# A change to a kernel

A Trainium2 kernel in raw Bass. Each change is traced through the code before it is run; then its result is given, and at the end why.

## The inputs

From the reference program:

~~~python
D_MODEL = 1024
BATCH = 1
SEQ = 512
DEPTH = 2
HEAD_DIM = 64
PLE_DIM = 256
GRID_W = 64
ROPE_THETA = 10000.0
RMS_EPS = 1e-6
D_FF = 2816
A_HEADS = 12
A_KV_HEADS = 4
A_GROUP = A_HEADS // A_KV_HEADS
A_RADIUS = 128
B_PAIRS = ((128, 1), (512, 4), (2048, 16))
B_SLOTS = 4
B_HEADS = B_SLOTS * len(B_PAIRS)
C_HEADS = D_MODEL // HEAD_DIM
NA_KH = 8
NA_KW = 16
A_Q = A_HEADS * HEAD_DIM
A_KV = A_KV_HEADS * HEAD_DIM
B_W = B_HEADS * HEAD_DIM
AB_IN = A_Q + 2 * A_KV + 3 * B_W
AB_OUT = A_Q + B_SLOTS * HEAD_DIM
C_IN = 3 * C_HEADS * HEAD_DIM
C_OUT = C_HEADS * HEAD_DIM
N_EVEN = (DEPTH + 1) // 2
N_ODD = DEPTH // 2
NEG_INF = -1e30
DEPTH_2 = 1
EPS = 1e-6
D_MIX = D_MODEL
HG_HEADS = 4
HG_DK = 128
HG_DV = 128
HG_WIDTH = HG_HEADS * HG_DV
HG_CHUNK = 64
NSA_HEADS = 8
NSA_KV_GROUPS = 2
NSA_HD = 64
NSA_WIDTH = NSA_HEADS * NSA_HD
NSA_KV = NSA_KV_GROUPS * NSA_HD
CMP_BLOCK = 32
CMP_STRIDE = 16
CMP_HIDDEN = 256
SEL_BLOCK = 64
N_SEL = 16
WINDOW = 512
Q_BLOCK = 128
TOP_K = 8
def setup_inputs(seed=0):
    out = dict(first_inputs(seed))
    for name, value in second_inputs(seed + 1).items():
        if name != "x":
            out[name + "_2"] = value
    return out
def setup_inputs(seed=0):
    import zlib
    import numpy as np
    out = dict(_drawn_inputs(seed))
    spreads = {}
    factors = {'sink_a': 56.32,
     'norm1_g_2': 2.969,
     'hg_norm_g_2': 16.467,
     'cmp_pos_k_2': 8.0,
     'cmp_b1_k_2': 60.97,
     'cmp_pos_v_2': 14.085,
     'cmp_b1_v_2': 64.0,
     'final_g_2': 7.93,
     'norm2_g_2': 4.7,
     'router_bias_2': 3.366}
    for name, (base, spread) in spreads.items():
        noise = np.random.default_rng([zlib.crc32(name.encode()), seed]).standard_normal(out[name].shape)
        drawn = base * np.exp(spread * noise) if base else spread * noise
        out[name] = __import__('jax').numpy.asarray(drawn.astype(out[name].dtype))
    for name, factor in factors.items():
        out[name] = (out[name] * factor).astype(out[name].dtype)
    return out
~~~

## The kernel

This version passes the check below. Parts that the changes do not touch are left out, as marked.

~~~python
from contextlib import ExitStack, contextmanager
import numpy as np
import concourse.bass as bass
from concourse import mybir
ALU = mybir.AluOpType
ACT = mybir.ActivationFunctionType
AX = mybir.AxisListType
F32 = mybir.dt.float32
F32R = mybir.dt.float32r
I32 = mybir.dt.int32
BF16 = mybir.dt.bfloat16
P = 128
T = 512
TT = T // P
D = 1024
KD = D // P
FF = 2816
NF = FF // P
HD = 64
NEG = -1e30
EPS = 1e-6
UNIT = KD * P
# ... lines 23 to 35 left out
N_PAIRS = [(0, 4), (1, 5), (2, 6), (3, 7)]
NORMS = ["ffn1_0", "mix_0", "ffn2_0", "ple_0", "ffn1_1", "mix_1", "ffn2_1", "ple_1", "norm1", "first", "norm2"]
# ... lines 38 to 62 left out
BASE, CUT = {}, {}
# ... lines 64 to 69 left out
PARTS = ["ffn1_0", "mix_0", "out_ab", "ffn2_0", "ple_0", "ffn1_1", "mix_1", "out_c", "ffn2_1", "ple_1", "norm1", "out_2",
         "norm2"]
PART_AT = {n: KD * k for k, n in enumerate(PARTS)}
# ... lines 73 to 80 left out
        self.eng, self.sem, self.n, self.turn = eng, sem, 0, None
# ... lines 82 to 97 left out
def block_kernel(nc, dr, out, stop_at=None):
    with ExitStack() as ctx:
        def sb(name, n):
            return ctx.enter_context(nc.sbuf_tensor(name, [P, n], F32))
        def sem(name):
            return ctx.enter_context(nc.semaphore(name))
        def tiles(ap, n):
            return ap.rearrange("p (a n) -> p a n", n=n)
        h_buf = sb("h_buf", KD * T)
        with ExitStack() as overlay:
            x_hi_buf, x_lo_buf = (overlay.enter_context(nc.sbuf_tensor(n, [P, KD * T], F32R)) for n in ("x_hi", "x_lo"))
        xn_buf = sb("xn_buf", KD * T)
        mixed_buf = sb("mixed_buf", KD * T)
        stage_buf = sb("stage_buf", 2 * UNIT)
        w_hi_buf, w_lo_buf = (ctx.enter_context(nc.sbuf_tensor(n, [P, 2 * UNIT], F32R)) for n in ("w_hi", "w_lo"))
# ... lines 113 to 118 left out
        mask = sb("mask", 3072)
# ... lines 120 to 127 left out
        std, rstd = stds[:, 0:T], stds[:, T:2 * T]
# ... lines 129 to 132 left out
        mod = sb("mod", 64)
        ps_t = ctx.enter_context(nc.psum_tensor("ps", [P, 8 * T], F32))
        h, xn, mixed = tiles(h_buf[:, :], T), tiles(xn_buf[:, :], T), tiles(mixed_buf[:, :], T)
        x_hi, x_lo = tiles(x_hi_buf[:, :], T), tiles(x_lo_buf[:, :], T)
        xc_hi, xc_lo = (tiles(hid_buf[:, a:a + KD * T], T) for a in (14336, 14336 + KD * T))
        stage, w_hi, w_lo = ([b[:, s * UNIT:(s + 1) * UNIT] for s in range(2)] for b in (stage_buf, w_hi_buf, w_lo_buf))
# ... lines 139 to 141 left out
        ps = tiles(ps_t[:, :], T)
# ... lines 143 to 154 left out
        def col(name):
            a, n = COLS[name]
            return cols[:, a:a + n]
# ... lines 158 to 163 left out
        parted = sem("parted")
        units_done = sem("units_done")
        evac_done = sem("evac_done")
        h_ready = sem("h_ready")
        acc_ready = sem("acc_ready")
# ... lines 169 to 173 left out
        x_hi_ready = sem("x_hi_ready")
        x_ready = sem("x_ready")
# ... lines 176 to 195 left out
        SUM_BANK = {n: 3 if n == "first" else 2 if n in ("ffn1_1", "norm1") else 7 for n in NORMS}
# ... lines 197 to 201 left out
        H_STAGES = ["ffn1_0", "mix_0", "ffn2_0", "ple_0", "ffn1_1", "mix_1", "ffn2_1", "ple_1", "first", "mix_2", "moe"]
        H_AT = {n: KD * (k + 1) for k, n in enumerate(H_STAGES)}
# ... lines 204 to 212 left out
        def plan_ab():
            q, kk = tiles(big[:, 0:12 * T], T), tiles(big[:, 12 * T:20 * T], T)
# ... lines 215 to 217 left out
            for p in range(6):
                for t in range(TT):
                    lo, hi = max(t - 1, 0), min(t + 2, TT)
                    n, a, b = (hi - lo) * P, (lo - t + 1) * P, 2 * (len(units) % 2)
                    units.append(dict(
                        mms=[(b + hf, 0, n, q[rows[hf], p, t * P:t * P + P], kk[rows[hf], p // 3, lo * P:hi * P])
# ... lines 224 to 229 left out
            for p in range(2):
                for t in range(TT):
                    tk = slice(t * P, t * P + P)
                    c0 = [[256 + (4 * g + 2 * p + hf) * HD for g in range(3)] for hf in range(2)]
                    units.append(dict(
                        mms=[(hf, 0, T, q[rows[hf], 6 + p, tk], kk[rows[hf], 2 + p, :]) for hf in range(2)]
# ... lines 236 to 245 left out
        def plan_c():
            q, kk = tiles(big[:, 0:8 * T], T), tiles(big[:, 8 * T:16 * T], T)
            v = tiles(big[:, 16 * T:16 * T + 8 * D], D)
            units = []
            for p in range(8):
                for t in range(TT):
                    lo, b = C_LO[t], 2 * (len(units) % 2)
                    slot = len(units) // 2 % 3
                    units.append(dict(
                        mms=[(b + hf, 0, 256, q[64 * hf:64 * hf + 64, p, t * P:t * P + P], kk[64 * hf:64 * hf + 64, p, lo:lo + 256])
# ... lines 256 to 264 left out
        R_NQ, R_NR, R_KCV, R_KSW = 12 * T, 16 * T, 20 * T, 22 * T
        R_VI = 24 * T
# ... lines 267 to 270 left out
        N_MASK = 1024
# ... lines 272 to 274 left out
        def plan_n():
            q, qr = tiles(big[:, R_NQ:R_NR], T), tiles(big[:, R_NR:R_KCV], T)
            kk = tiles(big[:, R_KSW:R_VI], T)
# ... lines 278 to 280 left out
            for p in range(4):
                for t in range(TT):
                    n, tk = (t + 1) * P, slice(t * P, t * P + P)
                    units.append(dict(
                        mms=[(2 * g + hf, n, qr[rows[hf], p, tk], kk[rows[hf], g, 0:n]) for g in range(2) for hf in range(2)],
                        mask=mask[:, N_MASK + 384 - t * P:N_MASK + 512], n=n, pair=p, t=t, first=t == 0, last=t == TT - 1,
# ... lines 287 to 292 left out
        fo = {n: sem(f"fo_{n}") for n in ("sc_ready", "sc_read", "exps", "pt_ready", "pts_act", "pts_dve", "pv", "out", "rden")}
        at = pairs = 0
# ... lines 295 to 299 left out
        for name, units in (("ab", plan_ab()), ("c", plan_c())):
# ... lines 301 to 310 left out
            FOLDED[name] = dict(units=units, at=at, pairs=pairs, qkv=sem(f"{name}_qkv"))
            at += len(units)
            pairs += units[-1]["pair"] + 1
        att = {n: sem(f"att_{n}") for n in ("mask_in", "qkv", "sc_ready", "sc_read", "exps", "probs", "pt_ready", "pts", "pv", "out",
                                            "c_ready", "c_less", "c_exp", "c_probs")}
        n_units, C_AT, turns_n = plan_n(), 3, 0
        for j, un in enumerate(n_units):
            un["pieces"] = list(range(turns_n, turns_n + un["t"] + 1))
            turns_n += un["t"] + 1
# ... lines 320 to 325 stand in the diff
        n_pt = [pt_buf[:, 0:2048], s_buf[:, 2048:4096]]
        n_neg, n_den = ([small[:, a + 4 * j:a + 4 * j + 4] for j in range(2)] for a in (0, 8))
        n_rden, n_fac = small[:, 16:20], small[:, 24:28]
        c_p, c_pt = mask[:, 1792:2816], sil_buf[:, :]
# ... lines 330 to 344 left out
        hg = {n: sem(f"hg_{n}") for n in ("mask_in", "row", "lbe", "decay", "qk", "mul", "rect", "x_near", "x_far", "x_sb", "pv",
                                          "o_sq", "o_sum", "o_std", "o_gain", "o_out", "q", "k")}
# ... lines 347 to 372 left out
        o_out = [sem(f"o_out{s}") for s in range(2)]
        EARLY, MIDDLE, LATE = (0, 1, 2, 3), (4, 5), (6, 7)
        row_in = [sem(f"row_in{k}") for k in EARLY + MIDDLE]
        fin = {n: sem(f"fin_{n}") for n in ("first", "row", "part", "mm", "sum", "std", "y")}
# ... lines 377 to 395 left out
        row = {(t, 0): sh_tok[:, t, :] for t in range(TT)}
# ... lines 397 to 404 left out
        before, iota_t = mask[:, 0:P], mask[:, P:P + T]
# ... lines 406 to 418 left out
        def u(phase):
            return BASE[phase][0]
# ... lines 421 to 681 left out
        def _(pe):
# ... lines 683 to 693 left out
            def keep_clock(bank, n, add=False):
                z = zeros[:, :].bitcast(BF16)
                for _ in range(n):
                    nc.tensor.matmul(ps[:, bank, 0:2 * P], z[:, 0:P], z[:, 0:2 * P], start=not add, stop=not add)
# ... lines 698 to 707 left out
            def spread_factor(name):
                if name == "ffn1_0":
                    pe.wait_ge(consts_in, 48)
                pe.wait_ge(factor, FACTOR_AT[name] + 1)
                token_rows(SUM_BANK[name], inv_first if name == "first" else inv_tok).then_inc(factor, 1)
# ... lines 713 to 742 left out
            def three(o, a_hi, a_lo, b_hi, b_lo, start, stop):
                nc.tensor.matmul(o, a_hi, b_hi, start=start, stop=False)
                nc.tensor.matmul(o, a_hi, b_lo, start=False, stop=False)
                return nc.tensor.matmul(o, a_lo, b_hi, start=False, stop=stop)
# ... lines 747 to 836 left out
            def token_major(phase):
                U = BASE[phase][0]
                for c, ch in enumerate(CHUNKS[phase]):
                    width, deep, first = ch["width"], ch["deep"], ch["first"]
                    hi, lo = (xc_hi, xc_lo) if ch["by_class"] else (x_hi, x_lo)
# ... lines 842 to 848 left out
                    for n in range(ch["units"]):
                        s = (first + n) % 2
                        pe.wait_ge(parted, CUT[phase] + first + n + 1)
                        wh, wl = (tiles(w[s][:, 0:deep * width], width) for w in (w_hi, w_lo))
# ... lines 853 to 878 left out
            def ffn(st):
# ... lines 880 to 883 left out
                with turns(KD // 2) as i:
                    for j in range(6):
# ... lines 886 to 889 left out
                        wh, wl = tiles(w_hi[j % 2], P), tiles(w_lo[j % 2], P)
# ... lines 891 to 896 left out
            def folded(name):
                a = FOLDED[name]
                units, at, evacuated = a["units"], a["at"], {"act": fo["pts_act"], "dve": fo["pts_dve"]}
# ... lines 900 to 914 left out
                def turn(j):
                    un = units[j]
                    pe.wait_ge(fo["exps"], 2 * (at + j + 1))
                    for k, _, _, c0, c1 in un["pieces"]:
                        bank_free(k)
                        for c in range(c0, c1):
                            hf, at_s, _ = un["chunks"][c]
# ... lines 922 to 974 left out
            def head_rows(hd):
                pe.wait_ge(factor, FACTOR_AT[f"head{hd}"] + 1)
                if hd in (1, 2):
                    pe.wait_ge(hg["o_out"], hd)
                token_rows(7 if hd == 3 else 6, hg_inv[hd]).then_inc(factor, 1)
            def gated():
                units = n_units
                pe.wait_ge(att["qkv"], 1)
                pe.wait_ge(hg["x_sb"], 8)
                def turn(k, srcs):
                    if k >= 2:
                        pe.wait_ge(att["pts"], k - 1)
# ... lines 987 to 998 stand in the diff
                    if i == 1:
                        pe.wait_ge(hg["o_std"], 4)
                        pe.wait_ge(hg["o_out"], 3)
                        for un in units:
                            for hf, q, kk, c in un["cmp"]:
                                last = nc.tensor.matmul(ps[:, 6 + hf, c:c + 32], q, kk, start=True, stop=True)
                        last.then_inc(att["c_ready"], 1)
# ... lines 1006 to 1020 stand in the diff
                                turn(c_pieces[hf], [c_p[:, T * hf + p * P:T * hf + p * P + P] for p in range(4)])
                    if i >= 3:
                        j = i - 3
                        un = units[j]
                        pe.wait_ge(att["pts"], un["pieces"][-1] + 1)
                        if un["first"] and un["pair"] >= 2:
                            pe.wait_ge(att["out"], un["pair"] - 1)
                        elif un["first"]:
                            pe.wait_ge(*((att["c_less"], 1) if un["pair"] == 0 else (hg["o_out"], 4)))
# ... lines 1030 to 1032 left out
                        for c, (hf, _, v) in enumerate(un["chunks"]):
                            last = nc.tensor.matmul(ps[64 * hf:64 * hf + 64, b, un["t"] * P:un["t"] * P + P], v,
                                                    n_pt[j % 2][:, c * P:c * P + P], start=(un["first"] and c < 2), stop=False)
                        if un["last"]:
                            for t in range(TT):
                                for hf in range(2):
                                    a = T * hf + un["pair"] * P
# ... lines 1040 to 1045 stand in the diff
                    if i == 0:
                        pe.wait_ge(evac_done, u("tok_2") + 2 + CHUNKS["tok_2"][0]["units"])
                    elif i == 16:
                        pe.wait_ge(evac_done, u("tok_2") + 2 + 8)
# ... lines 1050 to 1055 left out
                def scores(i):
# ... lines 1057 to 1063 left out
                    for t in range(TT):
# ... lines 1065 to 1067 left out
                        else:
                            half = 1 << (r - 1)
                            for a in range(0, P, 2 * half):
                                ks, qs = (slice(t * P + a + d, t * P + a + d + half) for d in (0, half))
                                last = nc.tensor.matmul(o[a:a + half, qs], hg_kw[:, hd, ks], hg_qw[:, hd, qs], start=True, stop=True)
                    last.then_inc(hg["qk"], 1)
                def near(hd):
                    pe.wait_ge(hg["q"], hg_at(7, hd))
                    pe.wait_ge(hg["k"], hg_at(7, hd))
                    if hd == 0:
                        pe.wait_ge(evac_done, u("tok_2") + 2 + 8)
# ... lines 1079 to 1252 left out
            def gate_up(s, n, js=range(2)):
                pe.wait_ge(bk["xt"], n + 1)
                for j in js:
                    pe.wait_ge(raw_parted[j], n + 1)
                    wh, wl = tiles(raw_hi[j], T), tiles(raw_lo[j], T)
# ... lines 1258 to 1272 left out
            def routed():
# ... lines 1274 to 1280 left out
                def down(s, i, last=False):
# ... lines 1282 to 1284 left out
                    wh, wl = (tiles(last_hi, D), tiles(last_lo, D)) if last else (tiles(raw_hi[2], D), tiles(raw_lo[2], D))
# ... lines 1286 to 1333 left out
            for st in STAGES:
                if st.startswith("ffn"):
                    ffn(st)
                elif st.startswith("ple"):
# ... lines 1338 to 1341 left out
                    pe.wait_ge(evac_done, U + 2)
                    for s in range(2):
                        pe.wait_ge(parted, CUT[f"pp_{l}"] + s + 1)
                        wh, wl = tiles(w_hi[s], T), tiles(w_lo[s], T)
                        for m in range(4):
# ... lines 1347 to 1350 left out
                            last.then_inc(units_done if m == 3 else p_step, 1)
# ... lines 1352 to 1358 left out
                elif st == "mix_1":
                    dense("in_c", st)
# ... lines 1361 to 1363 left out
                    dense("out_c", "out_c")
                elif st == "mix_2":
                    pe.wait_ge(evac_done, u("in_2") + 1)
                    weighted_sum()
                    spread_factor("norm1")
                    dense("in_2", "norm1")
                    norm_sum("first")
# ... lines 1371 to 1378 stand in the diff
                    router()
                    token_major_tokens()
                    U = u("shared")
                    pe.wait_ge(evac_done, U + 2)
# ... lines 1383 to 1401 left out
        def _(act):
# ... lines 1403 to 1405 left out
            def upper(phase, turn, step, j, n=UNIT):
                U = BASE[phase][0] + j
                s = U % 2
                act.wait_ge(loaded[s], turn * (8 * step) + 16 * (U // 2 + 1))
                if U >= 2:
                    act.wait_ge(units_done, turn * step + (U - 1))
                nc.scalar.activation(w_hi[s][:, 0:n], stage[s][:, 0:n], ACT.Copy).then_inc(upper_done, 1)
            def weights(phase, work=None, lead=None, beside=0, hook=None):
                each_unit(act, phase, upper, work, lead, beside, hook)
# ... lines 1415 to 1433 left out
            def weighted_squares(ks):
                for k in ks:
                    act.wait_ge(h_ready, H_AT["ple_1"] - KD + k + 1)
                    if k < 2:
                        act.wait_ge(sq_used, TILE_N["norm1"] + k - 1)
                    nc.scalar.activation(sq_tiles[k], h[:, k, :], ACT.Square, scale=both_gains[:, k:k + 1]).then_inc(sq_ready, 1)
            def raw_operand(name, m):
# ... lines 1441 to 1446 left out
                nc.scalar.activation(o, a, ACT.Copy, scale=g).then_inc(x_hi_ready, 1)
            def root_table():
                link(nc.scalar.activation(std[:, 0:1], eps[:, 0:1], ACT.Sqrt))
            def norm(name, part=True, shift=None):
# ... lines 1451 to 1455 left out
                    act.wait_ge(sum_ready, SUM_N[name] + 1)
                o, a = (std_tok, ps[:, SUM_BANK[name], 0:TT]) if name in BY_TOKEN else (std[:, :], ps[:, SUM_BANK[name], :])
                nc.scalar.activation(o, a, ACT.Sqrt, bias=eps_2 if name == "norm1" else eps[:, 0:1], scale=1.0 / D).then_inc(std_ready, 1)
# ... lines 1459 to 1468 stand in the diff
            def second_operand(l):
                act.wait_ge(units_done, u(f"gu_{l}_1"))
                for m in range(KD):
                    act.wait_ge(h_ready, H_AT[f"mix_{l}"] - KD + m + 1)
                    raw_operand(f"ffn2_{l}", m)
            def ffn(st):
                l, k = st[-1], int(st[3]) - 1
                U = u(f"gu_{l}_{k}")
                norm(st, part=False)
                def work(i, j):
                    if j == 0:
                        act.wait_ge(evac_done, i * 2 + (U + 3))
                        nc.scalar.activation(sil[:, 0, :], tmp[:, 1, :], ACT.Silu).then_inc(sil_ready, 1)
                    else:
                        act.wait_ge(mul_ready, i + (HID_AT[st] + 1))
                        nc.scalar.activation(hid_buf[:, bass.ds(i * T, T)], tmp[:, 0, :], ACT.Copy).then_inc(hid_hi_ready, 1)
                weights(f"gu_{l}_{k}", work)
                if st == "ffn1_0":
                    nc.scalar.activation(mod[:, 56:64], col("c"), ACT.Silu).then_inc(ada["c"], 1)
                def next_operand(i, j):
                    if j % 3 == 2:
                        act.wait_ge(h_ready, i * 2 + (H_AT[st] - KD + j // 3 + 1))
                        raw_operand(AFTER[st], i * 2 + j // 3)
                weights(f"down_{l}_{k}", next_operand)
            def folded(name):
                a = FOLDED[name]
                units, at = a["units"], a["at"]
# ... lines 1496 to 1533 left out
            def gated():
                units = n_units
                def evacuate(k, o):
                    act.wait_ge(att["pt_ready"], k + 1)
                    nc.scalar.activation(o, ps[:, 4 + k % 2, :], ACT.Copy).then_inc(att["pts"], 1)
                for i in range(len(units) + 2):
# ... lines 1540 to 1548 left out
                    if i < len(units):
# ... lines 1550 to 1552 left out
                        for g in range(2):
                            for hf in range(2):
                                k = 2 * g + hf
                                act.wait_ge(att["sc_read"], 4 * i + k + 1)
                                p = n_s[i % 3][:, T * k:T * k + n]
                                nc.scalar.activation(p, p, ACT.Exp, scale=-1.0, bias=n_neg[i % 2][:, k:k + 1],
                                                     accum_out=n_den[i % 2][:, k:k + 1]).then_inc(att["exps"], 1)
# ... lines 1560 to 1565 stand in the diff
                link(nc.scalar.activation(z, z, ACT.Sigmoid))
                act.wait_ge(hg["lbe"], 3)
                f = tiles(z, T)
                for hd in range(4):
                    last = nc.scalar.activation(f[:, hd, :], f[:, hd, :], ACT.Identity, scale=small[:, 84 + hd:85 + hd],
                                                bias=small[:, 80 + hd:81 + hd])
                last.then_inc(hg["decay"], 1)
            def sigmoids():
                gt = big[:, R_GATE:R_GATE + TT * 24]
                act.wait_ge(evac_done, u("tok_2") + 2 + 8)
                link(nc.scalar.activation(gt, gt, ACT.Sigmoid))
                act.wait_ge(cm["step"], 1)
                nc.scalar.activation(cm_t, cm_t, ACT.Sigmoid, scale=GELU_C).then_inc(cm["step"], 1)
            def hgrn():
                def rectangles(p):
                    for i in range(16 * p + 10, 16 * p + 16):
                        r, hd = hg_step(i)
                        half = 1 << (r - 1)
# ... lines 1584 to 1589 left out
                def near(hd):
# ... lines 1591 to 1593 left out
                    nc.scalar.activation(tiles(hg_far[hd % 2], P)[:, 0:6:5, :],
                                         tiles(ps[:, 3, 256 * (hd % 2):256 * (hd % 2) + 256], P), ACT.Copy).then_inc(hg["x_sb"], 1)
                def far(hd):
                    act.wait_ge(hg["x_far"], hd + 1)
                    nc.scalar.activation(hg_far[hd % 2][:, P:P + T], ps[:, 0 if hd == 3 else 2, :], ACT.Copy).then_inc(hg["x_sb"], 1)
# ... lines 1599 to 1633 left out
            for st in STAGES:
# ... lines 1635 to 1685 left out
                elif st == "mix_2":
                    weighted_squares(range(4, KD))
                    act.wait_ge(sq_used, TILE_N["norm1"] + 6)
                    nc.scalar.activation(sum_row, ps[0:1, 3, :], ACT.Copy).then_inc(hg["row"], 1)
                    norm("norm1", shift=mod[:, 0:8])
                    weights("in_2")
# ... lines 1692 to 1694 left out
                    hgrn_gates()
                    weights("tok_2")
                    hgrn()
# ... lines 1698 to 1707 stand in the diff
                        b = 2 + 2 * (t % 2)
                        nc.scalar.activation(x_tok[:, t, :], ps_t[:, b * T:b * T + D], ACT.Copy).then_inc(tab["xt_sb"], 1)
                    root_table()
# ... lines 1711 to 1715 left out
                    for k in range(KD):
                        act.wait_ge(xn_ready, XN_AT["norm2"] + k + 1)
                        nc.scalar.activation(xn[:, k, :], xn[:, k, :], ACT.Identity, bias=mod[:, 24 + k:25 + k]
                                             ).then_inc(x_hi_ready, 1)
                    act.wait_ge(tab["tok_ps"], 1)
                    nc.scalar.activation(g2_row, ps_t[:, 0:D], ACT.Copy).then_inc(tab["tok_sb"], 1)
                    act.wait_ge(tab["tok_ps"], 2)
                    nc.scalar.activation(fin_row, ps_t[:, 2 * T:2 * T + D], ACT.Copy).then_inc(tab["tok_sb"], 1)
# ... lines 1724 to 1730 left out
                    act.wait_ge(units_done, U + 2)
# ... lines 1732 to 1734 left out
                    def raw_part(s, j, landed, n=None):
# ... lines 1736 to 1738 left out
                        nc.scalar.activation(raw_hi[j], raw[s][j], ACT.Copy).then_inc(raw_upper[j], 1)
# ... lines 1740 to 1782 left out
                    def weights(ts):
                        for t in ts:
                            for j, k in enumerate(PE_ROWS):
                                n = t * TOP_K + k
                                last = nc.scalar.activation(eye_w[4 * t + j], eye[:, :], ACT.Copy, scale=slot_w[:, n:n + 1])
                        last.then_inc(tab["scaled"], 1)
# ... lines 1789 to 1806 left out
        def _(pool):
# ... lines 1808 to 1817 left out
            def weights(phase):
                each_unit(pool, phase, lower)
            def hgrn():
                def key(r, hd):
                    first, _ = hg_halves(hg_kw[:, hd, :], 1 << (r - 1))
# ... lines 1823 to 1916 left out
        def _(dve):
# ... lines 1918 to 1922 left out
            def clear_squares():
                link(nc.vector.memset(acc[:, :], 0.0))
            def add_square(hm):
                link(nc.vector.tensor_tensor(sq[:, 0, :], hm, hm, ALU.mult))
                link(nc.vector.tensor_tensor(acc[:, :], acc[:, :], sq[:, 0, :], ALU.add))
# ... lines 1928 to 1938 left out
            def raw_operand(name, m):
                if isinstance(m, int):
                    o, hi, a, g = x_lo[:, m, :], x_hi[:, m, :], h[:, m, :], col(f"g_{name}")[:, m:m + 1]
                else:
                    o, hi, a = (b[:, bass.ds(m * T, T)] for b in (x_lo_buf, x_hi_buf, h_buf))
                    g = col(f"g_{name}")[:, bass.ds(m, 1)]
                hi = hi.bitcast(F32)
                if name == "mix_1":
                    o, hi, a = o.rearrange("p (c r) -> p c r", r=8), hi.rearrange("p (c r) -> p c r", r=8), by_column(a)
                nc.vector.scalar_tensor_tensor(out=o, in0=a, scalar=g, in1=hi, op0=ALU.mult, op1=ALU.subtract).then_inc(x_ready, 1)
# ... lines 1949 to 1951 left out
            def scale(name):
# ... lines 1953 to 1957 left out
                o, a = rstd[:, :], std[:, :]
# ... lines 1959 to 1961 left out
            def columns(name):
                n = SPREAD[name]
                dve.wait_ge(rcol_ps, n + 1)
# ... lines 1965 to 1972 stand in the diff
                        ins = nc.vector.tensor_tensor(x_lo[:, k, :], mixed[:, k, :], hi, ALU.subtract)
                    else:
                        ins = nc.vector.scalar_tensor_tensor(out=x_lo[:, k, :], in0=mixed[:, k, :], scalar=shift[:, k:k + 1],
                                                             in1=hi, op0=ALU.add, op1=ALU.subtract)
                    ins.then_inc(x_ready, 1)
# ... lines 1978 to 1988 left out
            def residual(phase, name, factor, per=1, bank=0):
                U, n = BASE[phase]
                clear_squares()
                if phase == "down_0_0":
                    dve.wait_ge(ada["c"], 1)
                with link.loop(KD // 2, 4) as i:
                    for s in range(2):
                        if phase in ADA_PART:
                            for k in range(4 * s, 4 * s + 4):
                                ada_half(ADA_PART[phase], i, k)
                        dve.wait_ge(units_done, i * (2 * per) + (U + per * (s + 1)))
                        m = i * 2 + s
                        hm = h_buf[:, bass.ds(m * T, T)]
                        f = factor if isinstance(factor, float) else factor[:, bass.ds(m, 1)]
                        nc.vector.scalar_tensor_tensor(out=hm, in0=ps[:, bank + s, :], scalar=f, in1=hm,
                                                       op0=ALU.mult, op1=ALU.add).then_inc(h_ready, 1)
                        dve.wait_ge(h_ready, i * 2 + (H_AT[name] - KD + s + 1))
                        dve.sem_inc(evac_done, per)
                        add_square(hm)
                        if name in AFTER:
                            dve.wait_ge(x_hi_ready, i * 2 + (PART_AT[AFTER[name]] + s + 1))
                            raw_operand(AFTER[name], m)
                dve.sem_inc(acc_ready, 1)
# ... lines 2012 to 2091 left out
                        ins = nc.vector.tensor_tensor(d[:, :, ch["col"]:ch["col"] + width], ps[:, b:b + 4, 0:width], r, ALU.mult)
                    link(ins)
                    dve.sem_inc(evac_done, ch["units"])
            def folded(name):
                a = FOLDED[name]
                units, at = a["units"], a["at"]
# ... lines 2098 to 2100 left out
                for i in range(len(units) + 5):
                    if i < len(units):
# ... lines 2103 to 2110 left out
                        for g in range(parts):
                            for hf in range(2):
# ... lines 2113 to 2117 left out
                                last = nc.vector.tensor_tensor_reduce(
                                    out=scores_of(name, i, hf)[:, at_s:at_s + n], in0=ps[:, b, c:c + n], in1=add,
                                    scale=-1.0, scalar=least, op0=ALU.add, op1=ALU.min, accum_out=nm)
# ... lines 2121 to 2155 left out
            def gated():
# ... lines 2157 to 2182 left out
                for i in range(len(units) + 4):
                    if i < len(units):
                        un = units[i]
                        if i >= 3:
                            dve.wait_ge(att["pt_ready"], units[i - 3]["pieces"][-1] + 1)
                        for g in range(2):
                            if i == 0 and g == 1:
                                hgrn_head_out(2)
                                hgrn_inverse(3)
                            for hf in range(2):
# ... lines 2193 to 2202 stand in the diff
                        j = i - 1
                        un = units[j]
                        dve.wait_ge(att["exps"], 4 * j + 4)
                        link(nc.vector.reciprocal(n_rden, n_den[j % 2]))
                        gt = gates[:, un["t"], :].rearrange("p (h c) -> p h c", h=2)[:, :, 3 * un["pair"] + 1:3 * un["pair"] + 3]
                        link(nc.vector.tensor_tensor(n_fac.rearrange("p (g h) -> p h g", h=2), n_rden.rearrange("p (g h) -> p h g", h=2),
                                                     gt, ALU.mult))
                        for k in range(4):
# ... lines 2211 to 2216 stand in the diff
                        nc.vector.tensor_copy(mixed[:, 4 + un["pair"], :], ps[:, 6 + un["pair"] % 2, :]).then_inc(att["out"], 1)
            def compress_blocks():
                for kv in range(2):
                    pe_c = col("pe_k" if kv == 0 else "pe_v")
                    src = big[:, R_KCV + kv * T:R_KCV + (kv + 1) * T]
                    for g in range(2):
                        for par in range(2):
                            for half in range(2):
                                r = slice(64 * g, 64 * g + 64)
                                blk = (acc[:, 0:496] if kv == 1 and half == 0 else sq_buf[:, T:T + 496] if kv == 1 else
# ... lines 2227 to 2233 left out
            def compress_gelu():
                dve.wait_ge(units_done, u("cmp") + 8)
# ... lines 2236 to 2239 left out
                dve.sem_inc(evac_done, 8)
# ... lines 2241 to 2244 left out
                link(nc.vector.memset(big[:, R_VCMP:R_VCMP + 8 * HD], 0.0))
# ... lines 2246 to 2248 left out
            def compress_heads():
                dve.wait_ge(cm["step"], 4)
                nc.vector.tensor_copy(kcmp[:, 0:N_CMP], ps[:, 7, 256:256 + N_CMP])
                for t in range(TT):
# ... lines 2253 to 2263 stand in the diff
                m = small[:, 72:76]
                link(nc.vector.tensor_tensor(m, lg[:, 0:4], lg[:, 4:8], ALU.max))
# ... lines 2266 to 2297 left out
            def hgrn():
                dve.wait_ge(hg["mask_in"], 16)
                def query(r, hd):
                    _, second = hg_halves(hg_qw[:, hd, :], 1 << (r - 1))
# ... lines 2302 to 2552 left out
            for st in STAGES:
# ... lines 2554 to 2614 left out
                elif st == "mix_2":
# ... lines 2616 to 2632 left out
                    dve.sem_inc(acc_ready, 1)
                    U = u("in_2") + 12
                    for k in range(4):
                        dve.wait_ge(units_done, U + k + 1)
                        src = ps[:, k % 2, :]
                        nc.vector.tensor_scalar(big[:, R_NQ + k * T:R_NQ + (k + 1) * T], src, HD ** -0.5, None, ALU.mult)
                        link(rope_tile(src, big[:, R_NR + k * T:R_NR + (k + 1) * T], HD ** -0.5))
                        dve.sem_inc(evac_done, 1)
# ... lines 2641 to 2645 left out
                    compress_blocks()
                    token_units("tok_2", 0, 1, R_VI, T)
                    hgrn_decays()
# ... lines 2649 to 2657 stand in the diff
                    tables()
                    routed()
                    combine()
def _units(w, width=P):
    k, n = w.shape
    return np.ascontiguousarray(w.reshape(k // P, P, n // width, width).transpose(2, 1, 0, 3)).reshape(
        n // width, P, (k // P) * width)
def _chunks(phase, w):
    out = np.zeros((8, P, UNIT), np.float32)
# ... lines 2667 to 2675 left out
def _constants():
    q, kk = np.arange(P)[:, None], np.arange(896)[None, :]
# ... lines 2678 to 2699 left out
    for lv in range(7):
        half = 64 >> lv
# ... lines 2702 to 2715 left out
def _lay_out(i):
# ... lines 2717 to 2742 left out
    for t, lo in enumerate((0, 64, 192, 256)):
        qp, kp = 128 * t + np.arange(P)[:, None], lo + np.arange(256)[None, :]
        bias.append(np.where(c["mask_c"][t] == 0, rpb[:, kp % 8 - qp % 8 + 7, 63 - qp // 8 + kp // 8], np.float32(NEG)))
    a["rpb"] = np.stack(bias, axis=1).reshape(8, 2, 2, 2, P, 256).transpose(0, 2, 4, 3, 1, 5).reshape(16, P, D)
    a["ada"] = _units(f("w_ada_2")[0], T).reshape(12, P, 4, UNIT).transpose(0, 2, 1, 3).reshape(48, P, UNIT)
    order_n = [x for p in N_PAIRS for x in p]
    hq, hf, hi, hgt, nq, kc, vc, ks, vs, kw, vw, ng = np.split(
        f("w_in_2")[0], np.cumsum([512] * 5 + [128] * 6).tolist(), axis=1)
    a["in_2"] = _units(np.concatenate([hq, hf, hgt, _heads(nq, order_n), kc, vc, ks, kw], axis=1))
    a["tok_2"] = _chunks("tok_2", np.concatenate([hi, vs, vw, ng], axis=1))
# ... lines 2753 to 2759 stand in the diff
    a["exp_gu"] = gu.reshape(N_EXP, KD, P, 2 * EXP_H).transpose(0, 2, 1, 3).reshape(N_EXP, P, -1)
    a["exp_dn"] = dn.reshape(N_EXP, 2, P, D).transpose(0, 2, 1, 3).reshape(N_EXP, P, -1)
    gains = {"ffn1": "norm_ffn1", "mix": "norm_mix", "ffn2": "norm_ffn2", "ple": "norm_ple"}
    parts = []
    for n in NORMS + ["final"]:
        if n[-2] == "_":
# ... lines 2766 to 2791 left out
~~~

## The check

Each version is built for the chip and then run in the instruction-level simulator with its race detector on. The run must end, and the outputs must be finite and agree with the reference within bounds. A version can fail by a data race, a semaphore race, a deadlock, NaN or inf, wrong values, a read of memory that it has not written, or a refusal by the build. The simulator fills memory that was never written with NaN and refuses most reads of bytes that still belong to an earlier tile.

## Change 1, to the kernel above

~~~diff
--- before.py
+++ after.py
@@ -320,6 +320,9 @@
             if j == C_AT:
                 c_pieces = [turns_n, turns_n + 1]
                 turns_n += 2
+        half = {n: sem(f"half_{n}") for n in ("ps", "read")}
+        HALF_AT = 3
+        out_hi = tiles(hid_buf[:, 0:KD * T], T)
         es_ready = sem("es_ready")
         spread_at = [un["spread"][0] for f in FOLDED.values() for un in f["units"] if un["last"]]
         n_s = [xn_buf[:, 0:2048], xn_buf[:, 2048:4096], s_buf[:, 0:2048]]
@@ -987,12 +990,15 @@
                     for c, src in enumerate(srcs):
                         last = nc.tensor.transpose(ps[:, 4 + k % 2, c * P:c * P + P], src, eye[:, :])
                     last.then_inc(att["pt_ready"], 1)
+                def score(i, k):
+                    _, n, q, kk = units[i]["mms"][k]
+                    if 4 * i + k >= 3:
+                        pe.wait_ge(att["sc_read"], 4 * i + k - 2)
+                    nc.tensor.matmul(ps[:, (4 * i + k) % 3, 0:n], q, kk, start=True, stop=True).then_inc(att["sc_ready"], 1)
                 for i in range(len(units) + 3):
                     if i < len(units):
-                        for k, (b, n, q, kk) in enumerate(units[i]["mms"]):
-                            if i > 0:
-                                pe.wait_ge(att["sc_read"], 4 * i + k - 3)
-                            nc.tensor.matmul(ps[:, b, 0:n], q, kk, start=True, stop=True).then_inc(att["sc_ready"], 1)
+                        for k in range(3):
+                            score(i, k)
                     if i == 0:
                         head_sum(3)
                         head_rows(2)
@@ -1006,15 +1012,22 @@
                     if i == 2:
                         pe.wait_ge(att["c_less"], 1)
                         head_rows(3)
+                        spread_factor("first")
+                    if i < 2:
+                        score(i, 3)
+                    if i >= HALF_AT:
+                        first_half(i - HALF_AT)
                     if 2 <= i <= len(units) + 1:
                         j = i - 2
                         un = units[j]
                         if j == 2:
                             pe.wait_ge(att["pts"], un["pieces"][0] - 1)
-                            keep_clock(4 + un["pieces"][0] % 2, 24)
+                            keep_clock(4 + un["pieces"][0] % 2, 12)
                         pe.wait_ge(att["probs"], j + 1)
                         for m, k in enumerate(un["pieces"]):
                             turn(k, [n_s[j % 3][:, a:a + P] for _, a, _ in un["chunks"][4 * m:4 * m + 4]])
+                            if i < len(units) and m == min(1, un["t"]):
+                                score(i, 3)
                         if j == C_AT:
                             pe.wait_ge(att["c_probs"], 1)
                             for hf in range(2):
@@ -1040,6 +1053,37 @@
                                     last = nc.tensor.matmul(ps[64 * hf:64 * hf + 64, b, t * P:t * P + P], vcmp[:, 2 * t + hf, :],
                                                             c_pt[:, a:a + P], start=False, stop=(t == TT - 1))
                         last.then_inc(att["pv"], 1)
+            def out_weights(n):
+                pe.wait_ge(parted, CUT["out_2"] + n + 1)
+                return (tiles(w[n % 2], P) for w in (w_hi, w_lo))
+            def first_half(n):
+                m, at = n // 2, PART_AT["out_2"]
+                if n % 2 == 0:
+                    pe.wait_ge(half["read"], m + 1)
+                wh, wl = out_weights(m // 2)
+                for k in (2 * (n % 2), 2 * (n % 2) + 1):
+                    pe.wait_ge(x_ready, at + k + 1)
+                    c = 4 * (m % 2) + k
+                    last = three(ps[:, 3, :], wh[:, c, :], wl[:, c, :], out_hi[:, k, :], x_lo[:, k, :], k == 0, k == 3)
+                if n % 2 == 1:
+                    last.then_inc(units_done if m % 2 else half["ps"], 1)
+            def second_half():
+                at = PART_AT["out_2"]
+                pe.wait_ge(att["sc_read"], 4 * len(n_units))
+                for n in range(4):
+                    wh, wl = out_weights(4 + n)
+                    for ks in (range(4, 7), range(7, 8)) if n == 0 else (range(4, 8),):
+                        for m in (2 * n, 2 * n + 1):
+                            if m == 3:
+                                pe.wait_ge(half["read"], KD + 1)
+                            elif m >= 4:
+                                pe.wait_ge(h_ready, H_AT["mix_2"] - KD + m - 3)
+                            for k in ks:
+                                pe.wait_ge(x_ready, at + k + 1)
+                                c = 4 * (m % 2) + k - 4
+                                last = three(ps[:, m % 4, :], wh[:, c, :], wl[:, c, :], out_hi[:, k, :], x_lo[:, k, :], k == 4, k == 7)
+                            if k == 7:
+                                last.then_inc(units_done if m % 2 else half["ps"], 1)
             def hgrn():
                 q, v = tiles(big[:, R_HQ:R_HF], T), tiles(big[:, R_VI:R_VSW], T)
                 def bank_waits(i):
@@ -1371,8 +1415,7 @@
                     token_major("tok_2")
                     hgrn()
                     gated()
-                    spread_factor("first")
-                    dense("out_2", "out_2")
+                    second_half()
                 elif st == "moe":
                     token_major_h()
                     rows_of_gains()
@@ -1459,10 +1502,10 @@
                 if part:
                     for k in range(KD):
                         operand(k, xn_ready, XN_AT[name] + k + 1, shift=shift)
-            def operand(k, *ready, shift=None):
+            def operand(k, *ready, shift=None, hi=x_hi):
                 act.wait_ge(*ready)
                 if shift is None:
-                    ins = nc.scalar.activation(x_hi[:, k, :], mixed[:, k, :], ACT.Copy)
+                    ins = nc.scalar.activation(hi[:, k, :], mixed[:, k, :], ACT.Copy)
                 else:
                     ins = nc.scalar.activation(x_hi[:, k, :], mixed[:, k, :], ACT.Identity, bias=shift[:, k:k + 1])
                 ins.then_inc(x_hi_ready, 1)
@@ -1560,6 +1603,13 @@
                     if i == 3:
                         act.wait_ge(att["c_less"], 2)
                         nc.scalar.activation(c_p, c_p, ACT.Exp).then_inc(att["c_exp"], 1)
+                    if i in (1, 2):
+                        operand(i + 1, hg["o_out"], i + 2, hi=out_hi)
+                    if i in (7, 12, 16):
+                        upper("out_2", 0, 2, {7: 2, 12: 3, 16: 4}[i])
+                    if i in (9, 13, 17):
+                        p = (i - 9) // 4
+                        operand(4 + p, att["out"], p + 1, hi=out_hi)
             def hgrn_gates():
                 z = big[:, R_HF:R_HG]
                 act.wait_ge(evac_done, u("in_2") + 2 + 12)
@@ -1698,10 +1748,13 @@
                     upper("out_2", 0, 2, 0)
                     roots(3)
                     upper("out_2", 0, 2, 1)
+                    for k in range(2):
+                        operand(k, hg["o_out"], k + 1, hi=out_hi)
                     gated()
-                    for k in range(KD):
-                        operand(k, *((hg["o_out"], k + 1) if k < 4 else (att["out"], k - 3)))
-                    weights("out_2")
+                    upper("out_2", 0, 2, 5)
+                    operand(7, att["out"], 4, hi=out_hi)
+                    upper("out_2", 0, 2, 6)
+                    upper("out_2", 0, 2, 7)
                 elif st == "moe":
                     def h_tokens(t):
                         act.wait_ge(tab["xt_ps"], t + 1)
@@ -1965,8 +2018,8 @@
                 w = TT if name == "mix_1" else 2 * TT
                 link(nc.vector.tensor_copy(small[:, 424:424 + w], ps[:, 2, 0:w]))
                 dve.sem_inc(rcol_ready, 1)
-            def operand(name, shift=None):
-                for k in range(KD):
+            def operand(name, shift=None, ks=range(KD), x_hi=x_hi):
+                for k in ks:
                     dve.wait_ge(x_hi_ready, PART_AT[name] + k + 1)
                     hi = x_hi[:, k, :].bitcast(F32)
                     if shift is None:
@@ -2193,10 +2246,13 @@
                                 k, n = 2 * g + hf, un["n"]
                                 dve.wait_ge(att["sc_ready"], 4 * i + k + 1)
                                 nc.vector.tensor_tensor_reduce(
-                                    out=n_s[i % 3][:, T * k:T * k + n], in0=ps[:, k, 0:n], in1=un["mask"], scale=-1.0, scalar=3e38,
+                                    out=n_s[i % 3][:, T * k:T * k + n], in0=ps[:, (4 * i + k) % 3, 0:n], in1=un["mask"], scale=-1.0, scalar=3e38,
                                     op0=ALU.add, op1=ALU.min, accum_out=n_neg[i % 2][:, k:k + 1]).then_inc(att["sc_read"], 1)
                     if i == 2:
                         hgrn_head_out(3)
+                        first_rows()
+                    if i >= HALF_AT + 1 and (i - HALF_AT) % 2 == 1 and i <= HALF_AT + 2 * KD:
+                        add_half((i - HALF_AT - 1) // 2)
                     for step in {1: (0,), 3: (1,), 4: (2, 3)}.get(i, ()):
                         compressed(step)
                     if 1 <= i <= len(units):
@@ -2211,6 +2267,14 @@
                             p = n_s[j % 3][:, T * k:T * k + un["n"]]
                             ins = nc.vector.tensor_scalar(p, p, n_fac[:, k:k + 1], None, ALU.mult)
                         ins.then_inc(att["probs"], 1)
+                    if i in (1, 2, 3):
+                        operand("out_2", x_hi=out_hi, ks={1: (0, 1), 2: (2,), 3: (3,)}[i])
+                    if i >= HALF_AT and (i - HALF_AT) % 2 == 0 and i < HALF_AT + 2 * KD:
+                        first_norm((i - HALF_AT) // 2)
+                    if i == 5:
+                        clear_squares()
+                    if i in (10, 14, 18):
+                        operand("out_2", x_hi=out_hi, ks=(4 + (i - 10) // 4,))
                     if i >= 4 and units[i - 4]["last"]:
                         un = units[i - 4]
                         dve.wait_ge(att["pv"], i - 3)
@@ -2253,11 +2317,33 @@
                     r = slice(32 * t, 32 * t + N_CMP)
                     ins = nc.vector.tensor_copy(vcmp[r, 2 * t:2 * t + 2, :], tiles(ps[r, 7, 320:320 + 2 * HD], HD))
                 link(ins)
-            def first_norm():
+            def first_rows():
                 dve.wait_ge(factor, FACTOR_AT["first"] + 2)
-                for k in range(KD):
-                    nc.vector.scalar_tensor_tensor(out=h[:, k, :], in0=h[:, k, :], scalar=col("g_first")[:, k:k + 1],
-                                                   in1=ps[:, SUM_BANK["first"], :], op0=ALU.mult, op1=ALU.mult).then_inc(h_ready, 1)
+                nc.vector.tensor_copy(rstd[:, :], ps[:, SUM_BANK["first"], :]).then_inc(half["read"], 1)
+            def first_norm(k):
+                dve.wait_ge(half["read"], 1)
+                nc.vector.scalar_tensor_tensor(out=h[:, k, :], in0=h[:, k, :], scalar=col("g_first")[:, k:k + 1],
+                                               in1=rstd[:, :], op0=ALU.mult, op1=ALU.mult).then_inc(h_ready, 1)
+            def out_tile(n):
+                if n % 2 == 0:
+                    dve.wait_ge(half["ps"], n // 2 + 1)
+                else:
+                    dve.wait_ge(units_done, u("out_2") + n // 2 + 1)
+            def add_half(m):
+                out_tile(m)
+                dve.wait_ge(h_ready, H_AT["first"] - KD + m + 1)
+                nc.vector.scalar_tensor_tensor(out=h[:, m, :], in0=ps[:, 3, :], scalar=mod[:, 16 + m:17 + m], in1=h[:, m, :],
+                                               op0=ALU.mult, op1=ALU.add).then_inc(half["read"], 1)
+            def add_rest():
+                for m in range(KD):
+                    out_tile(KD + m)
+                    dve.wait_ge(half["read"], m + 2)
+                    nc.vector.scalar_tensor_tensor(out=h[:, m, :], in0=ps[:, m % 4, :], scalar=mod[:, 16 + m:17 + m], in1=h[:, m, :],
+                                                   op0=ALU.mult, op1=ALU.add).then_inc(h_ready, 1)
+                    dve.wait_ge(h_ready, H_AT["mix_2"] - KD + m + 1)
+                    add_square(h[:, m, :])
+                dve.sem_inc(evac_done, KD)
+                dve.sem_inc(acc_ready, 1)
             def hgrn_bounds():
                 lbs = small[:, 64:72]
                 lg = col("lb")
@@ -2649,9 +2735,8 @@
                     token_units("tok_2", 1, 1, R_VSW, 256)
                     hgrn()
                     gated()
-                    operand("out_2")
-                    first_norm()
-                    residual("out_2", st, mod[:, 16:24])
+                    operand("out_2", x_hi=out_hi, ks=(7,))
+                    add_rest()
                 elif st == "moe":
                     norm("norm2", xn)
                     router()
@@ -2753,7 +2838,8 @@
     a["cmp"] = np.stack([x for n in ("k", "v") for x in
                          f(f"cmp_w1_{n}_2")[0].reshape(4, 4, P, 256).transpose(0, 2, 1, 3).reshape(4, P, UNIT)])
     w = f("w_out_2")[0]
-    a["out_2"] = _units(np.concatenate([w[:512]] + [w[512 + x * HD:512 + (x + 1) * HD] for x in order_n], axis=0))
+    w = np.concatenate([w[:512]] + [w[512 + x * HD:512 + (x + 1) * HD] for x in order_n], axis=0)
+    a["out_2"] = np.ascontiguousarray(w.reshape(2, 4, P, 4, 2, P).transpose(0, 3, 2, 4, 1, 5)).reshape(8, P, UNIT)
     down = f("w_sh_dn_2")[0].reshape(2, P, 2, 512).transpose(2, 1, 0, 3).reshape(2, P, 1024)
     a["shared"] = np.concatenate([_units(f("w_sh_gu_2")[0]), down], axis=0)
     gu, dn = f("w_exp_gu_2")[0], f("w_exp_dn_2")[0]
~~~

### Trace

1. Hunks in diff order.
 - Setup: two semaphores `half_ps` and `half_read`, `HALF_AT = 3`, and `out_hi` on `hid_buf[:, 0:4096]`.
 - PE `gated`: scores rotate over banks 0 to 2, and the fourth score is issued later. `spread_factor("first")` moves to i=2, `first_half` is added and `keep_clock` is shortened.
 - PE new functions: `first_half` in bank 3, and `second_half` in banks 0 to 3.
 - PE `mix_2`: the dense call is removed.
 - ACT: `operand` gains `hi`; operands and `upper` calls go inside and around `gated`.
 - DVE: `operand` gains `ks` and `x_hi`; score reads use the rotated bank. `first_rows`, `first_norm(k)`, `add_half`, `add_rest` and an early `clear_squares` are added.
 - Host: `out_2` is laid out as (half, column group, p, 2 m, 4 k, P).

2. Score banks. Score s=4i+k writes bank s%3 after `sc_read >= s-2`, which means score s-3, the last user of that bank, has been read. DVE reads `(4 * i + k) % 3`. For s=3: bank 0, wait 1. For s=63: bank 0, wait 61. The first three have no wait, but `hg["x_sb"], 8` precedes them and covers the ACT copies from banks 0, 2 and 3. Writer and reader agree.

3. Does the late fourth score deadlock?
 - At i=0 PE issues s=0..2, the head work, then s=3. DVE reads k=0,1, then `hgrn_head_out(2)`, which needs `head_rows(2)`, issued before s=3. `hgrn_inverse(3)` follows, and then k=2,3.
 - At i=1 the fourth score follows the compressed scores. Those need `o_out` 3, produced in DVE trip 0.
 - At i=2 it follows the first turn of unit 0, which needs `probs` 1 from DVE trip 1. `c_less` 1 is attributed to `compressed(0)` in DVE trip 1; that body is left out.
 - At i=9 the turns are of unit 7 (t=3, four pieces). The score is issued after piece 1 and needs `sc_read` 37, which is only score 36. `turn(k)` waits `pts >= k-1`, so pieces 0 and 1 need only evacuations of earlier pieces. ACT may therefore take the exps or the evacuations first, and no cycle arises.

4. Bank 3. The fourth score no longer uses it. At i=2 `token_rows` writes it; `first_rows` copies it to `rstd` and sets `half_read` to 1. `first_half(0)` at i=3 waits for 1. For m, the even half waits `m + 1`, and `add_half(m)` raises the count to m+2. For m=7, n=14 at PE i=17 waits 8, given by `add_half(6)` at DVE i=16. `second_half` waits `KD + 1` = 9 before m=3. Reads and writes of the bank are ordered.

5. Does `first_rows` at i=2 wait on something later? It needs `FACTOR_AT["first"] + 2`, which is PE's increment after `head_rows(3)`. The producer of `inv_first` and its +1 is left out. In the printed old code PE also reached this wait after `head_rows(3)`, and no printed DVE line between `hgrn_inverse(3)` and the old `first_norm` makes it, but helper bodies such as `compressed` are not printed. PE finishes matmuls in program order by the Trainium skill's TensorE page, so the two factor increments keep their order.

6. DVE counts. `first_norm` runs at i=3,5,..,17 for k=0..7; `add_half` at i=4,6,..,18 for m=0..7; the loop reaches 19. `add_half(m)` waits the matching `h_ready`, given one trip earlier. PE reaches `first_half(2m+1)` at i=4+2m, before the turn that releases that trip's fourth score. PE's range ends at 18, giving n=15. The last trip fits.

7. Completion counts. Odd m raises `units_done` and even m raises `half_ps`: four each in each half. `out_tile(8+m)` asks `half_ps` 5..8 or `units_done` u+5..u+8. `units_done` still totals 8, and `add_rest` adds 8 to `evac_done` and 1 to `acc_ready`, as `residual` did. `h_ready` receives eight from `first_norm` and then eight from `add_rest`.

8. Weights. `upper` j=2 at ACT i=7 waits `units_done` u+1, which is m=1, n=3, PE i=6. j=3 at 12 needs m=3 (PE i=10); j=4 at 16 needs m=5 (i=14). PE consumes unit 2 at i=11 and unit 3 at i=15. Unit 5 needs m=7 at PE i=18, after ACT's last gated trip, with no return dependency. Unit 6 needs unit 4, which needs operand 7, issued by ACT before unit 6. No cycle. The Pool loop and the loads are left out.

9. Host layout. Rows split as half, k, p; columns as group, m%2, j. A unit's column index is 4*(m%2)+k, matching `c` in both halves. In `second_half`, `k - 4` gives the right chunk.

10. Operands. `x_hi` and `x_lo` are allocated in an overlay that closes before `xn_buf` and `mixed_buf`, so `x_hi` would share bytes with the `n_s` score buffers in `xn_buf`. Is that why `out_hi` differs? It avoids precisely that overwrite. `x_lo[k]` shares bytes with `mixed[k]` and is written only after `x_hi_ready`, after ACT's read. ACT writes operands 0..7 in order, and DVE's `ks` follow in the same order. Operand 3 waits `o_out` 4, from DVE trip 2. Operands 4, 5, 6 wait `att["out"]` 1, 2, 3, raised at DVE i=7, 11, 15; ACT takes them at 9, 13, 17.

11. Does `out_hi` overwrite live data? `R_NQ` is 12*T, and `in_2` places q, f and gate first, so if `big` is `hid_buf`, columns 0 to 8T would be the hgrn q and f. ACT writes tiles 0 and 1 after `roots(3)`, which should follow `head_sum(3)` on PE, issued after PE's hgrn call. Queries, keys and values of `gated` lie at 12T and above. The exact R_H* offsets and any expert prefetch into that range are left out.

12. `rstd` must live from i=2 to 17. No printed gated line writes it; `compressed` is left out. `clear_squares` at i=5 follows the last `compressed` step, and `add_square` is the next printed user of `acc`.

13. `second_half`: `sc_read` 64 frees banks 0 to 2. Groups m=0 and m=1 interleave only in separate banks, so neither clears the other's written-bits. For m≥4 the wait `h_ready` at m-3 of `mix_2` covers the read of bank m%4. The final `k == 7` test uses the loop variable correctly on both passes for n=0.

14. Names and legality. `half` as a semaphore dictionary is shadowed only inside functions that assign their own local. `out_hi` has the dtype of `xc_hi`, already used as matmul input. The DVE updates have at most one PSUM input. Two more semaphores are small growth.

15. Weighing. No printed line fails. The riskiest new access is `out_hi` over `hid_buf`, closed as far as shown by the hgrn chain through `roots(3)` and `o_out`; next is bank 3, closed by `half["read"]`. Remaining doubt lies in left-out aliases (`rstd`, prefetch targets, the source of the `first` factor). The forecast is a pass.

Verdict before the run: it passes the check (chance of passing: 73 in 100).

### Result

The version passed the check. It also gave the right result on a Trainium2 chip.

## Why change 1 passed

A near version failed with a data race:

~~~text
RaceCondition: Single-core race (core 0)
WRITE(x_hi) without proper synchronization with prior op WRITE(xn_buf) which is DVE instruction #1467, but this WRITE is only synchronized with DVE instructions through #1465.
Prior Instruction I-13072 : DVE TENSOR_TENSOR_REDUCE_ADD_MIN wait:S[att_sc_ready]>=1 out=[dt.float32@xn_buf_set:[[4096, 128], [1, 128]], dt.float32@small_set:[[512, 128], [1, 1]]] in=[dt.float32@ps_set:[[4096, 128], [1, 128]], dt.float32@mask_set+1408:[[3072, 128], [1, 128]], 300000000000000000000000000000000000000, -1] isa_opcode=174 verify=True op_name=TENSOR_TENSOR_REDUCE_ADD_MIN rd1_en=True subdim=0 shape=CustomDveShape.TTSS imm2=0.0 row=1 perf_max=0 stateful=False 
[cut]
~~~

From that version to this one (the hunks that bear on the fault; 6 others are left out):

~~~diff
--- before.py
+++ after.py
@@ -323,4 +323,5 @@
         half = {n: sem(f"half_{n}") for n in ("ps", "read")}
         HALF_AT = 3
+        out_hi = tiles(hid_buf[:, 0:KD * T], T)
         es_ready = sem("es_ready")
         spread_at = [un["spread"][0] for f in FOLDED.values() for un in f["units"] if un["last"]]
@@ -1502,8 +1503,8 @@
                     for k in range(KD):
                         operand(k, xn_ready, XN_AT[name] + k + 1, shift=shift)
-            def operand(k, *ready, shift=None):
+            def operand(k, *ready, shift=None, hi=x_hi):
                 act.wait_ge(*ready)
                 if shift is None:
-                    ins = nc.scalar.activation(x_hi[:, k, :], mixed[:, k, :], ACT.Copy)
+                    ins = nc.scalar.activation(hi[:, k, :], mixed[:, k, :], ACT.Copy)
                 else:
                     ins = nc.scalar.activation(x_hi[:, k, :], mixed[:, k, :], ACT.Identity, bias=shift[:, k:k + 1])
@@ -1604,10 +1605,10 @@
                         nc.scalar.activation(c_p, c_p, ACT.Exp).then_inc(att["c_exp"], 1)
                     if i in (1, 2):
-                        operand(i + 1, hg["o_out"], i + 2)
+                        operand(i + 1, hg["o_out"], i + 2, hi=out_hi)
                     if i in (7, 12, 16):
                         upper("out_2", 0, 2, {7: 2, 12: 3, 16: 4}[i])
                     if i in (9, 13, 17):
                         p = (i - 9) // 4
-                        operand(4 + p, att["out"], p + 1)
+                        operand(4 + p, att["out"], p + 1, hi=out_hi)
             def hgrn_gates():
                 z = big[:, R_HF:R_HG]
@@ -1749,8 +1750,8 @@
                     upper("out_2", 0, 2, 1)
                     for k in range(2):
-                        operand(k, hg["o_out"], k + 1)
+                        operand(k, hg["o_out"], k + 1, hi=out_hi)
                     gated()
                     upper("out_2", 0, 2, 5)
-                    operand(7, att["out"], 4)
+                    operand(7, att["out"], 4, hi=out_hi)
                     upper("out_2", 0, 2, 6)
                     upper("out_2", 0, 2, 7)
~~~

The easiest place to break was the destination of the early high operands. `x_hi` is allocated in an overlay that closes before `xn_buf` is allocated. The message's x_hi/xn_buf pair shows that the two share bytes. `n_s[0]` and `n_s[1]` lie in `xn_buf` and hold scores throughout `gated()`.

The near version wrote `x_hi` from `operand(k, hg["o_out"], k + 1)` before ACT's `gated()`. Its prior write is the k=0 score of unit 0: it waits `att_sc_ready>=1` and fills columns 0 to 127 of `xn_buf`. Tile 0 of `x_hi` covers columns 0 to 511, so the unordered write is likely `operand(0, ...)`; the message cut does not print it. `o_out` 1 is raised before the score writes and so does not cover them; ACT was synchronized only through DVE #1465, not #1467.

`out_hi = tiles(hid_buf[:, 0:KD * T], T)` moves these writes to another buffer, with ACT, DVE and PE all redirected.

In the original kernel the `x_hi` writes came after ACT's `gated()`, whose `att["sc_read"]` waits reach 64 and whose evacuations follow the transposes of the scores. The deciding rule, from the code and the message, is that a write over aliased bytes must be ordered after their earlier users on the other engines, here by a wait that covers them. The near version's run on a chip: not run.

The trace in hindsight. Step 10 decided it: it asked why `out_hi` differs, placed `x_hi` over the `n_s` buffers, and named the overwrite that the near version's message reports. The counts in steps 2 to 9 and 13 recompute as written, including `sc_read` 37 for score 39 and `half_read` 8 before n=14.

Steps 3, 5, 8, 11 and 12 leaned on left-out lines: `compressed`, the `inv_first` producer, Pool and the loads, the R_H* offsets, and users of `rstd`. The simulator pass shows no race or wrong value from these in that run, and the chip result was right as well.

To carry over. When a write is moved ahead of a phase that it used to follow, check which buffers alias its destination and whether its new wait covers their users in that phase. Here the wait on `o_out` 1 could not order a write over the score slots.
